# A change to a kernel

A Trainium2 kernel in raw Bass. Each change is traced through the code before it is run; then its result is given, and at the end why.

## The inputs

From the reference program:

~~~python
D_MODEL = 1024
BATCH = 1
SEQ = 512
DEPTH = 1
CHUNK = 64
Q_BLOCK = 128
CONV_DIM = D_MODEL // 2
CONV_WIDTH = 3
N_HEADS = 8
NOPE_DIM = 64
ROPE_DIM = 32
V_DIM = 64
Q_LORA = 384
KV_LORA = 256
ROPE_THETA = 10000.0
D_FF = 2816
PLE_DIM = 256
EPS = 1e-6
QK_DIM = NOPE_DIM + ROPE_DIM
SPLIT_SIZES = (CONV_DIM, CONV_DIM, CONV_DIM, Q_LORA, KV_LORA, ROPE_DIM, D_MODEL, D_MODEL)
N_IN = CONV_DIM * 3 + Q_LORA + KV_LORA + ROPE_DIM + 2 * D_MODEL
DEPTH_2 = 2
N_MIXERS = 3
EXPAND = 2
D_INNER = EXPAND * D_MODEL
GLA_HEADS = 4
GLA_DK = D_MODEL // GLA_HEADS
GLA_DV = D_INNER // GLA_HEADS
GLA_RANK = 16
GLA_GATE_NORM = 16.0
GLA_CHUNK = 64
DSA_HEADS = 16
DSA_HEAD_DIM = D_INNER // DSA_HEADS
IDX_HEADS = 8
IDX_DIM = 64
TOPK_MAX = 256
ATTN_SCALE = DSA_HEAD_DIM ** -0.5
INDEX_SCALE = (IDX_HEADS ** -0.5) * (IDX_DIM ** -0.5)
CONV_WIDTH_2 = 31
ROPE_THETA_2 = 500000.0
DSA_ROT_DIM = DSA_HEAD_DIM // 4
IDX_ROT_DIM = IDX_DIM // 4
ALPHA = (2 * DEPTH_2) ** 0.25
NORM_EPS = 1e-5
def setup_inputs(seed=0):
    out = dict(first_inputs(seed))
    for name, value in second_inputs(seed + 1).items():
        if name != "x":
            out[name + "_2"] = value
    return out
def setup_inputs(seed=0):
    import zlib
    import numpy as np
    out = dict(_drawn_inputs(seed))
    spreads = {}
    factors = {'g_q_lat': 8.0,
     'g_kv_lat': 7.359,
     'b_ffn_conv': 7.149,
     'gla_b_a_2': 7.194,
     'gla_gn_g_2': 8.0}
    for name, (base, spread) in spreads.items():
        noise = np.random.default_rng([zlib.crc32(name.encode()), seed]).standard_normal(out[name].shape)
        drawn = base * np.exp(spread * noise) if base else spread * noise
        out[name] = __import__('jax').numpy.asarray(drawn.astype(out[name].dtype))
    for name, factor in factors.items():
        out[name] = (out[name] * factor).astype(out[name].dtype)
    return out
~~~

## The kernel

This version passes the check below. Parts that the changes do not touch are left out, as marked.

~~~python
import numpy as np
from contextlib import ExitStack
import concourse.bass as bass
from concourse import mybir
F32 = mybir.dt.float32
F32R = mybir.dt.float32r
I32 = mybir.dt.int32
U32 = mybir.dt.uint32
ACT = mybir.ActivationFunctionType
ALU = mybir.AluOpType
P = 128
T = 512
QT = T // P
D = 1024
KD = D // P
CONV = 512
JC = CONV // P
NH, NOPE, ROPE, VD = 8, 64, 32, 64
# ... lines 19 to 21 left out
HJ = JF // 2
# ... lines 23 to 30 left out
DH, DHD = 16, 128
IH, ID = 8, 64
# ... lines 33 to 45 left out
U0 = {}
_n = 0
for _name, _count in STAGES:
    U0[_name] = _n
    _n += _count
LOADS = _n
# ... lines 52 to 58 stand in the diff
    return U0["attn"] + ATTN_UNITS.index(name)
ATTN_PE = [("q", 1), ("s0", 0), ("s1", 0), ("s2", 0), ("s3", 0), ("t1", 0), ("s1", 1), ("s0", 1), ("t0", 0), ("t2", 0), ("s2", 1),
           ("s3", 1), ("t3", 0), ("q", 2), ("o", 0), ("t1", 1), ("t0", 1), ("t3", 1), ("t2", 1), ("o", 1)]
ATTN_ACT = [("qf", 1), ("kh", 1), ("e1", 0), ("e0", 0), ("e2", 0), ("qh", 1), ("n0", 0), ("n1", 0), ("cy0", 0), ("h1", 0), ("h0", 0),
            ("n2", 0), ("e0", 1), ("e1", 1), ("e3", 0), ("h2", 0), ("n3", 0), ("h3", 0), ("n1", 1), ("qf", 2), ("e3", 1), ("chi", 0),
            ("e2", 1), ("n3", 1), ("n0", 1), ("h1", 1), ("oh", 0), ("h0", 1), ("n2", 1), ("kh", 2), ("h3", 1), ("h2", 1), ("qh", 2),
# ... lines 65 to 109 left out
    def __init__(self, sem, names, n=1):
        self.sem, self.names, self.n = sem, names, n
        self.per = len(names)
        self.credit = max(self.per, 1)
        self.total = self.credit + n * self.per
        self.next = 0
    def at(self, name, i=0):
        return i * self.per + (self.credit + self.names.index(name) + 1)
    def done(self, ins, name):
        assert self.names[self.next] == name, (self.names[self.next], name)
        self.next = (self.next + 1) % self.per
        ins.then_inc(self.sem, 1)
# ... lines 122 to 127 left out
def build(nc, ins, out):
    ctx = ExitStack()
    with ctx:
        def sb(name, shape, dt):
            return ctx.enter_context(nc.sbuf_tensor(name, shape, dt))
        def sem(name):
            return ctx.enter_context(nc.semaphore(name))
        raw = sb("raw", [P, RAW, 8 * P], F32)
        w_hi = sb("w_hi", [P, SLOTS, 8, P], F32R)
        w_lo = sb("w_lo", [P, SLOTS, 8, P], F32R)
        op_hi = sb("op_hi", [P, KD, T], F32R)
        op_lo = sb("op_lo", [P, KD, T], F32R)
# ... lines 140 to 145 left out
        fx = sb("fx", [P, 12, T], F32)
        rope_cos = sb("rope_cos", [P, 3, T], F32)
        rope_sin = sb("rope_sin", [P, 3, T], F32)
# ... lines 149 to 151 left out
        ps = [ctx.enter_context(nc.psum_tensor(f"bank{b}", [P, T], F32)) for b in range(8)]
# ... lines 153 to 158 left out
        rs, acc, sq = fx[:, 0, :], fx[:, 1, :], fx[:, 2, :]
        def pair(at, n, x=r2):
# ... lines 161 to 163 left out
        qn_hi, qn_lo = pair(0, 3, area)
        kvn_hi, kvn_lo = pair(6, 2, area)
        aq_hi, aq_lo = pair(10, 1, area)
        ak_hi, ak_lo = pair(12, 2, area)
        ob_hi, ob_lo = pair(0, 4)
        apt_hi, apt_lo = pair(16, 4)
        av_hi, av_lo = pair(24, 4)
        ya_hi, ya_lo = pair(8, 4)
# ... lines 172 to 194 left out
        DSA_TURNED = (5, 6, 2, 5)
# ... lines 196 to 209 left out
        landed = [sem(f"landed{r}") for r in range(RAW)]
        hi_ready = sem("hi_ready")
        split_ready = sem("split_ready")
        unit_done = sem("unit_done")
        gain_in, p_in, pos_in = sem("gain_in"), sem("p_in"), sem("pos_in")
        x_in = [sem(f"x_in{n}") for n in range(KD // 2)]
        cst_in, out_sem = sem("cst_in"), sem("out_sem")
        v_in = sem("v_in")
        pool_held, dve_held = sem("pool_held"), sem("dve_held")
        cleared = sem("cleared")
        S = {}
        def stage(name, n, act, dve, pe):
            S[name] = {"act": Steps(sem(f"act_{name}"), act, n), "dve": Steps(sem(f"dve_{name}"), dve, n),
# ... lines 223 to 236 stand in the diff
        stage("attn", 1,
              ["qf_0", "kh_0"] + [f"vh{t}" for t in V4] + ["qh_0"] + sum([attn_period(ATTN_ACT, p) for p in range(NH // 2)], []),
              ["ct_0", "sw_0", "ss_0", "qc_0", "qa_0", "kl_0"] + [f"vl{t}" for t in V4] + ["ql_0"]
              + sum([attn_period(ATTN_DVE, p) for p in range(NH // 2)], []),
              ["q_0"] + sum([attn_period(ATTN_PE, p) for p in range(NH // 2)], []))
        stage("mix", KD // 2,
              sum([[f"sa{x}", f"sb{x}", f"hi{x}"] for x in "ab"], []),
              sum([[f"{a}{x}" for a in ("ga", "gb", "ma", "mb", "mx", "lo")] for x in "ab"], []), [])
# ... lines 245 to 249 left out
        for half in (0, 1):
# ... lines 251 to 308 left out
        stage("dsa", 1, dsa_act,
              sum([dsa_slot(DSA_DVE, n) + [f"ol_{x}" for x in dsa_late(n - DH + 3)] for n in range(-3, DH)], []) + [x for m in M8 for x in (f"f{m}", f"acc{m}")],
              sum([dsa_slot(DSA_PE, n) for n in range(-2, DH)], []) + [f"y{m}" for m in M8 if m % 2 == 0])
        ln_stage("ln2")
        stage("ple3", KD // 2, [f"g{x}" for x in "ab"], [f"{a}{x}" for x in "ab" for a in ("e", "h")], [])
        ORDER = ["start", "lat", "attn", "mix", "wo", "res1", "up0", "rope", "down0", "up1", "down1", "res2",
                 "ple1", "res3", "gla_a", "gla", "gla_end", "ln1", "ple2", "idx", "dsa", "ln2", "ple3"]
        def enter(eng, who, name, others=("act", "dve", "pe")):
            k = ORDER.index(name)
            if k:
                before = S[ORDER[k - 1]][who]
                eng.wait_ge(before.sem, before.total)
            if who == "pe":
                used = U0[name] if name in U0 else 0
                if used:
                    eng.wait_ge(unit_done, used)
            mine = S[name][who]
            eng.sem_inc(mine.sem, mine.credit)
            for other in others:
                if other != who:
                    eng.wait_ge(S[name][other].sem, S[name][other].credit)
            return S[name]["act"], S[name]["dve"], S[name]["pe"]
        block = ctx.enter_context(nc.Block())
        @block.sync
        def _(sp):
# ... lines 334 to 351 stand in the diff
                if name[0] == "z":
                    load_from(u0 + n, r)
                elif name[0] == "p":
# ... lines 355 to 361 left out
            def load_from(u, r):
                sp.dma_start(raw[:, r, :], ins["weights"][u]).then_inc(landed[r], 16)
            n = LOADS
            load_from(0, 0)
            sp.dma_start(gain[:, :], ins["gains"]).then_inc(gain_in, 16)
            for k in range(KD // 2):
                sp.dma_start(h[:, 2 * k:2 * k + 2], ins["x"][2 * k:2 * k + 2].rearrange("k p t -> p k t")).then_inc(x_in[k], 16)
                if k == 0:
                    load_from(1, 1)
            sp.dma_start(cst[:, :], ins["consts"]).then_inc(cst_in, 16)
            for u in range(2, RAW):
                load_from(u, u)
            for i, name in enumerate(("positions", "positions_2")):
                sp.dma_start(rope_cos[:, i].bitcast(I32), ins[name].broadcast_to([P, T])).then_inc(pos_in, 16)
            first = -(-U0["mix"] // RAW)
            rounds = U0["dsa"] // RAW
            for u in range(RAW, first * RAW):
                sp.wait_ge(split_ready, u - RAW + 1)
# ... lines 380 to 385 left out
            with sp.Fori(first, rounds) as k:
                for r in range(RAW):
                    sp.wait_ge(split_ready, k * RAW + (r - RAW + 1))
                    load(k * RAW + (r - 2), r)
            for u in range(rounds * RAW, n):
                sp.wait_ge(split_ready, u - RAW + 1)
                if U0["dsa"] <= u < U0["ln2"]:
                    load_dsa(u, DSA_UNITS[u - U0["dsa"]], u % RAW)
                else:
                    load_from(u - 2, u % RAW)
            end = S[ORDER[-1]]
            for who in ("act", "dve", "pe"):
                sp.wait_ge(end[who].sem, end[who].total)
            sp.dma_start(out.rearrange("k p t -> p k t"), h).then_inc(out_sem, 16)
# ... lines 400 to 432 stand in the diff
                    split(k * RAW + r, r, True)
            for u in range(rounds * RAW, LOADS):
                pool.wait_ge(landed[u % RAW], 16 * (u // RAW + 1 - missing(u)))
                split(u, u % RAW, True)
        @block.tensor
        def _(pe):
# ... lines 439 to 442 left out
            def blocks(o, s, kbs, xh, xl, stop=True, start=True):
                for n, (kb, k) in enumerate(kbs):
                    mm = split_mm(o, w_hi[:, s, kb], w_lo[:, s, kb], xh[:, k], xl[:, k],
                                  start and n == 0, stop and n == len(kbs) - 1)
                return mm
            def unit(u, parity, bank, xh=op_hi, xl=op_lo):
                pe.wait_ge(split_ready, u + 1)
                blocks(ps[bank][:, :], parity, [(k, k) for k in range(8)], xh, xl).then_inc(unit_done, 1)
            def full_sum(bank, x=acc):
                return pe.matmul(ps[bank][:, :], ones, x, start=True, stop=True)
            def blockwise(u0, before, units=range(4)):
                d = S[before]["dve"]
                for c in units:
                    pe.wait_ge(split_ready, u0 + c + 1)
                    for kk in range(2):
                        k = 2 * c + kk
                        pe.wait_ge(d.sem, d.at(f"lo{k}"))
                        for m in range(4):
                            mm = split_mm(ps[m][:, :], w_hi[:, c % 2, 4 * kk + m], w_lo[:, c % 2, 4 * kk + m],
                                          op_hi[:, k], op_lo[:, k], k == 0, k == KD - 1)
                    mm.then_inc(unit_done, 1)
# ... lines 464 to 471 left out
            unit(u + 4, 0, 5)
            pe.wait_ge(d.sem, d.at("acc2"))
            z.done(full_sum(7), "sum_q")
            unit(u + 5, 1, 6)
            pe.wait_ge(d.sem, d.at("acc4"))
            z.done(full_sum(0, fx[:, 9, :]), "sum_kv")
            lat_d = d
# ... lines 479 to 484 stand in the diff
                    pe.wait_ge(split_ready, u + 1)
                    if n >= 2:
# ... lines 487 to 492 stand in the diff
                if n >= NH:
                    return
                u = attn_unit(f"h{n}")
                pe.wait_ge(split_ready, u + 1)
                if n:
                    pe.wait_ge(d.sem, d.at(f"kl_{n - 1}"))
                z.done(blocks(ps[0][:, :], u % 2, [(k, k) for k in range(3)], qn_hi, qn_lo), f"q_{n}")
            def mla_key(n):
# ... lines 501 to 503 left out
                blocks(ps[0][:, :], attn_unit(f"h{n}") % 2, [(3 + k, k) for k in range(2)], kvn_hi, kvn_lo).then_inc(unit_done, 1)
            def mla_score(q, n):
                pe.wait_ge(d.sem, d.at(f"ql_{n}"))
                pe.wait_ge(d.sem, d.at(f"kl_{n}"))
# ... lines 508 to 514 left out
            def mla_turn(q, n):
# ... lines 516 to 521 left out
                for kt in range(q + 1):
                    mm = pe.transpose(ps[5 + q % 2][:, kt * P:(kt + 1) * P], p[:, kt * P:(kt + 1) * P], ident)
                z.done(mm, f"t{q}_{n}")
            def mla_values(n):
# ... lines 526 to 529 left out
                for kt in range(QT):
                    c = kt * P
                    mm = split_mm(ps[7][:, c:T], av_hi[:, kt, v], av_lo[:, kt, v], apt_hi[:, kt, c:T], apt_lo[:, kt, c:T],
                                  kt == 0, kt == QT - 1)
                z.done(mm, f"o_{n}")
            pe.wait_ge(lat_d.sem, lat_d.at("z2"))
            conv_unit(0, 0, 8)
            conv_unit(1, 0, 8)
            pe.wait_ge(lat_d.sem, lat_d.at("lo2"))
            lat_a = S["lat"]["act"]
            pe.wait_ge(lat_a.sem, lat_a.at("sqrt_kv"))
# ... lines 541 to 556 stand in the diff
                x, y = 2 * p, 2 * p + 1
                c = 3 * p + 2
                mla_query(y)
# ... lines 560 to 589 left out
                mla_turn(3, y)
                conv_unit(c + 2, 4, 5)
                mla_turn(2, y)
# ... lines 593 to 614 stand in the diff
            a, d, z = enter(pe, "pe", "wo", ())
            with pe.Fori(0, KD // 2) as i:
                u = i * 2 + U0["wo"]
                pe.wait_ge(split_ready, u + 1)
                blocks(ps[0][:, :], 0, [(k, k) for k in range(KD - 1)], mix_hi, mix_lo, stop=False)
                pe.wait_ge(mix_d.sem, mix_d.at("lob", mix_last))
                blocks(ps[0][:, :], 0, [(KD - 1, KD - 1)], mix_hi, mix_lo, start=False).then_inc(unit_done, 1)
# ... lines 622 to 624 left out
            def ple_proj(name, k):
                a, d, z = S[name]["act"], S[name]["dve"], S[name]["pe"]
                pe.wait_ge(d.sem, d.at("pl1"))
                for m in range(KD):
                    c = m // 4
                    if m % 4 == 0:
                        pe.wait_ge(split_ready, U0[name] + c + 1)
                    if m >= 4:
                        pe.wait_ge(a.sem, a.at(f"e{m - 4}"))
                    mm = blocks(ps[4 + m % 4][:, :], c % 2, [(2 * (m % 4) + n, n) for n in range(2)], p_hi, p_lo)
                    if m % 4 < 3:
                        z.done(mm, f"e{m}")
                    else:
                        mm.then_inc(unit_done, 1)
# ... lines 639 to 645 left out
            for half in (0, 1):
# ... lines 647 to 661 left out
                pe.wait_ge(up_d.sem, up_d.at("lo", HJ - 2))
                a, d, z = enter(pe, "pe", name, ())
                reader, step = (a, "f") if half == 0 else (a, "sq")
                with pe.Fori(0, 2) as i:
                    for m2 in range(2):
# ... lines 667 to 669 left out
                        for v in range(3):
                            c = 3 * m2 + v
                            pe.wait_ge(split_ready, i * 6 + (U0[name] + c + 1))
                            for kb in range(8):
# ... lines 674 to 678 left out
                                    pe.wait_ge(up_d.sem, up_d.at("lo", HJ - 1))
                                mm = split_mm(ps[2 * m2 + m][:, :], w_hi[:, c % 2, kb], w_lo[:, c % 2, kb],
                                              f_hi[:, k], f_lo[:, k], k == 0, k == HJ - 1)
                            mm.then_inc(unit_done, 1)
# ... lines 683 to 701 left out
            pe.wait_ge(split_ready, u + 6)
            for m in range(KD):
                if m >= 4:
                    pe.wait_ge(d.sem, d.at(f"mn{m - 4}"))
                mm = blocks(ps[4 + (m + 1) % 4][:, :], 1, [(m, 0)], ga_hi, ga_lo)
                if m < KD - 1:
                    z.done(mm, f"a{m}")
                else:
                    mm.then_inc(unit_done, 1)
# ... lines 711 to 714 left out
            def gla_head(name, i, last):
                a, d, z = S[name]["act"], S[name]["dve"], S[name]["pe"]
                base = i * 16 + U0[name]
                def products(b):
                    for j in range(QT):
# ... lines 720 to 724 left out
                        mm = split_mm(ps[bank][:, o:o + n], ks_h[:, t], ks_l[:, t], qj_h[:, q0:q0 + n], qj_l[:, q0:q0 + n],
# ... lines 726 to 729 left out
                for c in range(4):
                    s = c % 2
                    pe.wait_ge(split_ready, base + (c + 1))
                    for t in range(QT):
                        for kk in range(2):
                            k = 2 * c + kk
                            wh = w_hi[:, s, 4 * kk:4 * kk + 4].rearrange("p k n -> p (k n)")
                            wl = w_lo[:, s, 4 * kk:4 * kk + 4].rearrange("p k n -> p (k n)")
                            mm = split_mm(ps[4 + t][:, :], op_hi[:, k, t * P:(t + 1) * P], op_lo[:, k, t * P:(t + 1) * P],
                                          wh, wl, k == 0, k == KD - 1)
                    mm.then_inc(unit_done, 1)
# ... lines 741 to 751 left out
                pe.wait_ge(a.sem, a.at("z3", i))
                pe.wait_ge(d.sem, d.at("atl", i))
                for b in range(4):
                    for j in range(QT):
                        o = GLA_PACK[j]
                        mm = split_mm(ps[b][:, j * P:T], gv_hi[:, j, b * P:(b + 1) * P], gv_lo[:, j, b * P:(b + 1) * P],
# ... lines 758 to 768 left out
                for m in range(KD):
                    c = first + m // 2
                    if m % 2 == 0:
                        pe.wait_ge(split_ready, base + (c + 1))
                    if m >= 4:
                        pe.wait_ge(d.sem, d.at(f"y{m - 4}", i))
                    for k in range(4):
                        if m == 0:
                            pe.wait_ge(d.sem, d.at(f"ol{k}", i))
                        mm = blocks(ps[m % 4][:, :], c % 2, [(4 * (m % 2) + k, k)], go_hi, go_lo, k == 3, k == 0)
                    if m % 2 == 0:
                        z.done(mm, f"y{m}")
                    else:
                        mm.then_inc(unit_done, 1)
# ... lines 783 to 799 left out
            before = S["ple2"]["dve"]
            a, d, z = enter(pe, "pe", "idx", ())
            u = U0["idx"]
            pe.wait_ge(split_ready, u + 1)
            pe.wait_ge(before.sem, before.at("loa", KD // 2 - 1))
            blocks(ps[0][:, :], u % 2, [(k, k) for k in range(KD - 1)], x2_hi, x2_lo, stop=False)
            pe.wait_ge(before.sem, before.at("lob", KD // 2 - 1))
# ... lines 807 to 812 left out
            for n, (name, width) in enumerate((("v", P), ("wi", IH))):
                c = u + 6 + n
                pe.wait_ge(split_ready, c + 1)
                for t in range(QT):
                    for k in range(KD):
                        mm = split_mm(ps[2 + n][:, t * width:(t + 1) * width], x2_hi[:, k, t * P:(t + 1) * P],
                                      x2_lo[:, k, t * P:(t + 1) * P], w_hi[:, c % 2, k, 0:width], w_lo[:, c % 2, k, 0:width],
                                      k == 0, k == KD - 1)
                mm.then_inc(unit_done, 1)
# ... lines 822 to 834 left out
            def dsa_projection(n, first, end):
                if first == 0:
                    pe.wait_ge(split_ready, dsa_unit(f"p{n}") + 1)
                    if n >= 2:
                        pe.wait_ge(a.sem, a.at(f"qf_{n - 2}"))
                mm = blocks(ps[n % 2][:, :], dsa_unit(f"p{n}") % 2, [(k, k) for k in range(first, end)], x2_hi, x2_lo, end == 8, first == 0)
                if end == 8:
                    mm.then_inc(unit_done, 1)
# ... lines 843 to 856 left out
            def dsa_turn(q, n):
# ... lines 858 to 863 left out
                for kt in range(q + 1):
                    mm = pe.transpose(ps[DSA_TURNED[q]][:, kt * P:(kt + 1) * P], p[:, kt * P:(kt + 1) * P], ident)
                z.done(mm, f"t{q}_{n}")
            def dsa_values(n):
# ... lines 868 to 872 left out
                for kt in range(QT):
                    c = kt * P
                    mm = split_mm(ps[7][:, c:T], dv_hi[:, 0, c:c + P], dv_lo[:, 0, c:c + P], dpt_hi[:, kt, c:T], dpt_lo[:, kt, c:T],
                                  kt == 0, kt == QT - 1)
                z.done(mm, f"o_{n}")
            def dsa_out(pair, c, first=0, end=8):
                u = dsa_unit(f"P{pair}c{c}")
                if first == 0:
                    pe.wait_ge(split_ready, u + 1)
                for b in range(first, end):
# ... lines 883 to 893 left out
                    mm = split_mm(ps[bank][:, :], w_hi[:, u % 2, b], w_lo[:, u % 2, b], oz_hi(k), oz_lo(k), k == 0, k == DH - 1)
                    if b == 3 and c == 3:
                        z.done(mm, f"y{2 * pair}")
                if end == 8:
                    mm.then_inc(unit_done, 1)
# ... lines 899 to 945 left out
        def _(act):
            def hi(steps, name, o, i_):
                steps.done(act.activation(o, i_, ACT.Copy), name)
# ... lines 949 to 951 left out
            def load_roots():
                act.activation(st[:, 52 + spare[0]:53 + spare[0]], const("one"), ACT.Sqrt, bias=const("eps"))
                spare[0] += 1
# ... lines 955 to 971 left out
            for m in M8:
                act.wait_ge(x_in[m // 2], 16)
                a.done(act.activation(op_hi[:, m], h[:, m], ACT.Copy, scale=gcol("g_mix_pre", m)), f"hi{m}")
                if m >= 3:
                    act.wait_ge(d.sem, d.at(f"acc{m - 2}"))
                a.done(act.activation(sqs(m) if m else ps[7][:, :], h[:, m], ACT.Square), f"sq{m}")
            act.wait_ge(cst_in, 16)
            load_roots()
# ... lines 980 to 990 stand in the diff
                if b == 4:
# ... lines 992 to 1004 stand in the diff
            a, d, z = enter(act, "act", "attn", ())
            def mla_query_in(n):
                if n >= NH:
# ... lines 1008 to 1012 left out
            def mla_key_high(n):
                if n >= NH:
                    return
                act.wait_ge(unit_done, attn_unit(f"h{n}") + 1)
# ... lines 1017 to 1039 left out
                   ps[5 + q % 2][:, 0:P * (q + 1)].rearrange("p (k t) -> p k t", t=P))
            def mla_out_high(n):
                act.wait_ge(z.sem, z.at(f"o_{n}"))
# ... lines 1043 to 1049 stand in the diff
            for p in range(NH // 2):
                x, y = 2 * p, 2 * p + 1
                mla_query_in(y)
# ... lines 1053 to 1108 left out
            act.wait_ge(z.sem, z.at("sum"))
# ... lines 1110 to 1121 left out
            act.wait_ge(d.sem, d.at("rs"))
            root(a, "sqrt2", rs, 7, D, "eps")
            for half in (0, 1):
# ... lines 1125 to 1141 left out
                    ffn_block(1, 2)
                first = 1 if half else 3
                ffn_block(first - 1, 4)
# ... lines 1145 to 1165 stand in the diff
                                act.wait_ge(d.sem, d.at(f"acc{m - 2}", i))
# ... lines 1167 to 1172 stand in the diff
                for m in M8:
                    i, x = m // 2, "ab"[m % 2]
                    act.wait_ge(unit_done, U0[name] + max(m, 3) + 1)
# ... lines 1176 to 1185 left out
            def residual(name):
                a, d, z = enter(act, "act", name)
                load_roots()
                act.wait_ge(z.sem, z.at("sum"))
# ... lines 1190 to 1210 left out
            for m in M8:
                act.wait_ge(a.sem, a.at(f"ab{m}"))
# ... lines 1213 to 1283 left out
            def layer_norm(name, k):
                a, d, z = enter(act, "act", name)
                split_p(a, k)
                act.wait_ge(z.sem, z.at("sum"))
# ... lines 1288 to 1305 left out
            def copy_out(b):
                act.wait_ge(unit_done, u + b + 1)
                if b >= 2:
                    act.wait_ge(d.sem, d.at(["lo0", "lo1", "lo2", "lo3"][b - 2]))
# ... lines 1310 to 1401 left out
        def _(dve):
# ... lines 1403 to 1406 left out
            def add(steps, name, o, x, y):
# ... lines 1408 to 1410 left out
            def sync(steps, name, i=0):
                dve.wait_ge(steps.sem, steps.at(name, i))
            def at(tile, i):
                return tile[:, bass.ds(i, 1), :].rearrange("p a t -> p (a t)")
# ... lines 1415 to 1424 left out
            def rotate(steps, step, n, i, f, tmp, table, rows, half):
                size = 2 * half
                swap = [(r + half) % size + (r - r % size) if r % 32 < size else r for r in range(32)]
                if step == "sw":
                    dve.sem_inc(dve_held, 1)
                    steps.done(dve.stream_shuffle(tmp[rows, :], f[rows, :], swap), f"sw{n}")
                elif step == "qc":
                    sync(steps, f"sw{n}", i)
                    mul(steps, f"qc{n}", f[rows, :], f[rows, :], rope_cos[rows, table, :])
                elif step == "ss":
                    mul(steps, f"ss{n}", tmp[rows, :], tmp[rows, :], rope_sin[rows, table, :])
# ... lines 1436 to 1442 stand in the diff
                    sync(d, f"ang{n}")
                magic = 1.5 * 2 ** 23
                d.done(dve.tensor_scalar(turns, ang, 1.0 / (2 * np.pi), magic, ALU.mult, ALU.add), "turn")
                sync(d, "turn")
                d.done(dve.tensor_scalar(turns, turns, magic, None, ALU.subtract), "whole")
                sync(d, "whole")
                for n, part in enumerate(TURN):
# ... lines 1450 to 1458 stand in the diff
            a, d, z = enter(dve, "dve", "start")
            sqs = sweep((2, 11))
            for m in M8:
                sync(a, f"hi{m}")
                stt(d, f"lo{m}", op_lo[:, m], h[:, m], gcol("g_mix_pre", m), op_hi[:, m].bitcast(F32), ALU.mult, ALU.subtract)
                if m:
                    sync(a, f"sq{m}")
                    if m > 1:
                        sync(d, f"acc{m - 1}")
                    add(d, f"acc{m}", acc if m == KD - 1 else ps[7][:, :], ps[7][:, :], sqs(m))
            sync(a, "sqrt")
# ... lines 1470 to 1477 stand in the diff
                dve.wait_ge(unit_done, U0["lat"] + max(b, 3) + 1)
                mul(d, f"z{b}" if b < 5 else "kr", lat[:, b] if b < 5 else fx[:, 10, :], ps[b if b < 4 else b + 1][:, :], rs)
# ... lines 1480 to 1489 stand in the diff
            sync(a, "sq4")
            add(d, "acc4", fx[:, 9, :], fx[:, 9, :], fx[:, 2, :])
            def normalised(b):
                stt(d, f"n{b}", lat[:, b], lat[:, b], gcol("g_q_lat", b) if b < 3 else gcol("g_kv_lat", b - 3),
                    fx[:, 8 + (b > 2), :], ALU.mult, ALU.mult)
            def low_part(b):
                sync(a, f"hi{b}")
                o_hi, o_lo = (qn_hi[:, b], qn_lo[:, b]) if b < 3 else (kvn_hi[:, b - 3], kvn_lo[:, b - 3])
# ... lines 1498 to 1551 left out
            def mla_mask(q, n):
# ... lines 1553 to 1555 left out
                dve.sem_inc(dve_held, 1)
# ... lines 1557 to 1572 left out
            def conv_scaled(step, j):
# ... lines 1574 to 1576 left out
                dve.wait_ge(unit_done, attn_unit(f"c{n}") + 1)
# ... lines 1578 to 1693 left out
            for half in (0, 1):
# ... lines 1695 to 1717 left out
                with dve.Fori(0, (HJ - first) // 2) as i:
                    for e in range(2):
                        blk = i * 2 + (first + e)
                        ffn_block(blk, [blk * 2 + (U0[name] + n + 1) for n in range(2)], 4 if e else 6)
# ... lines 1722 to 1728 stand in the diff
                    clear(acc)
                    with dve.Fori(0, 2) as i:
                        for m in range(4):
                            dve.wait_ge(unit_done, i * 6 + (U0[name] + 3 * (m // 2) + 2 + m % 2))
                            fm = at(fbuf, i * 4 + m)
                            add(d, f"f{m}", fm, fm, ps[m][:, :])
                            sync(a, f"sq{m}", i)
# ... lines 1736 to 1786 left out
            def gla_head(name, i, i0, last):
# ... lines 1788 to 1822 left out
                dve.sem_inc(dve_held, 1)
# ... lines 1824 to 1957 left out
            def dsa_mask(q, n):
                sync(z, f"s{q}_{n}")
                bias = fx[:, 3 + q, 0:P * (q + 1)] if q else const("causal")[:, T - P:T]
                dve.sem_inc(dve_held, 1)
# ... lines 1962 to 2027 left out
def weight_units(a):
# ... lines 2029 to 2031 left out
        at = 0
# ... lines 2033 to 2041 left out
        for at, c, n in pieces:
# ... lines 2043 to 2081 left out
    for half in range(2):
        first = half * HJ
# ... lines 2084 to 2089 left out
        down = a["w_ffn_down"][0][half * HJ * P:(half + 1) * HJ * P]
# ... lines 2091 to 2131 left out
    for half, heads in enumerate((range(DH // 2 + 2), range(DH // 2 + 2, DH))):
# ... lines 2133 to 2141 left out
def constants():
# ... lines 2143 to 2156 left out
        half = rot // 2
        inv = (np.float32(1.0) / np.float32(theta) ** (np.arange(half, dtype=np.float32) * np.float32(2.0 / rot))).astype(np.float32)
        f, s = np.zeros(P, np.float32), np.ones(P, np.float32)
        on = r % period < rot
# ... lines 2161 to 2163 left out
    tables = [frequencies(THETA_1, ROPE, 32), frequencies(THETA_2, DHD // 4, 32), frequencies(THETA_2, ID // 4, ID)]
# ... lines 2165 to 2189 left out
~~~

## The check

Each version is built for the chip and then run in the instruction-level simulator with its race detector on. The run must end, and the outputs must be finite and agree with the reference within bounds. A version can fail by a data race, a semaphore race, a deadlock, NaN or inf, wrong values, a read of memory that it has not written, or a refusal by the build. The simulator fills memory that was never written with NaN and refuses most reads of bytes that still belong to an earlier tile. The race detector takes semaphore waits and drains, with what follows from them, as order. Queue order serves between TensorE's matmuls and transposes, except in the row-tile case below; on another engine it does not order a compute instruction's write after an earlier compute instruction's read, whatever the distance. It also counts as data races, when nothing orders them, two engines on one PSUM bank and 32-partition quadrant, reads included; two matmuls from different row tiles of one tiling mode into one bank and quadrant; and two Pool instructions in which different Q7 cores both read or both write the same 16 partitions, the cores being counted from each operand's start partition. A wait on an engine's compute instruction covers its earlier compute instructions. Most reads of SBUF or PSUM bytes last written under another tensor's name are refused, padding included.

## Change 1, to the kernel above

~~~diff
--- before.py
+++ after.py
@@ -52,7 +52,7 @@
 UNITS = LOADS - 2
 RAW = 4
 SLOTS = 2
-ATTN_UNITS = ["c0", "c1", "h0", "V", "none"] + [x for p in range(NH // 2) for x in (
+ATTN_UNITS = ["c0", "c1", "h0", "V0", "V1"] + [x for p in range(NH // 2) for x in (
     f"h{2 * p + 1}", f"c{3 * p + 2}", f"c{3 * p + 3}", f"h{2 * p + 2}", f"c{3 * p + 4}")
     if int(x[1:]) < (NH if x[0] == "h" else 3 * JC)]
 def attn_unit(name):
@@ -223,14 +223,14 @@
                        "pe": Steps(sem(f"pe_{name}"), pe, n)}
         M8 = range(KD)
         stage("start", 1,
-              [f"{a}{m}" for m in M8 for a in ("hi", "sq")] + ["sqrt", "sin", "abs", "cos"],
+              [f"{a}{m}" for m in M8 for a in ("hi", "sq")] + ["sqrt", "sin", "abs"],
               [f"{a}{m}" for m in M8 for a in ("lo", "acc") if (a, m) != ("acc", 0)]
-              + ["rs", "pos", "ang0", "turn", "whole", "red1", "red2", "red3", "clip", "quarter", "sin0"],
+              + ["rs", "pos", "ang0", "turn", "whole", "red1", "red2", "red3", "clip"],
               ["sum"])
         LB = range(5)
         stage("lat", 1,
-              [f"sq{b}" for b in LB] + ["sqrt_q", "sqrt_kv"] + [f"hi{b}" for b in LB] + ["k0h", "k1h"],
-              ["z0", "z1", "z2", "acc1", "acc2", "z3", "z4", "acc4", "rs_q", "n0", "n1", "lo0", "n2", "lo1", "lo2"]
+              [f"sq{b}" for b in LB] + ["cos", "sqrt_q", "hi0", "hi1", "hi2", "sqrt_kv", "hi3", "hi4", "k0h", "k1h"],
+              ["z0", "z1", "z2", "quarter", "acc1", "sin0", "acc2", "z3", "z4", "acc4", "rs_q", "n0", "n1", "lo0", "n2", "lo1", "lo2"]
               + ["rs_kv", "n3", "n4", "lo3", "lo4", "rs2", "kr", "swap", "swap_sin", "kr_cos", "kr_rot", "k0l", "k1l"],
               ["sum_q", "sum_kv"])
         V4 = range(QT)
@@ -334,18 +334,14 @@
             def load(u, r):
                 sp.dma_start(raw[:, r, :], ins["weights"][bass.ds(u, 1)].rearrange("a p n -> (a p) n")).then_inc(landed[r], 16)
             def load_attn(name, r):
-                if name == "none":
-                    return
-                if name != "V":
+                if name[0] != "V":
                     n = int(name[1:])
                     load_from(U0["attn"] + n + (NH if name[0] == "c" else 0), r)
                     return
                 heads = ins["weights"][U0["attn"]:U0["attn"] + NH].rearrange("(a b) p n -> p b a n", b=2)
-                for k in range(2):
-                    for b in range(2):
-                        o = (3 + k) * P + b * VD
-                        sp.dma_start(raw[:, r, k * T:(k + 1) * T].rearrange("p (a b n) -> p b a n", b=2, n=VD)[:, b],
-                                     heads[:, b, :, o:o + VD]).then_inc(v_in, 16)
+                for b in range(2):
+                    o = (3 + int(name[1])) * P + b * VD
+                    sp.dma_start(raw[:, r, 0:T].rearrange("p (a b n) -> p b a n", b=2, n=VD)[:, b], heads[:, b, :, o:o + VD]).then_inc(v_in, 16)
             def load_dsa(u, name, r):
                 n = int(name[1:].partition("c")[0])
                 u0 = U0["dsa"] - 2
@@ -400,33 +396,28 @@
             sp.wait_ge(out_sem, 16)
         @block.gpsimd
         def _(pool):
-            value, none = attn_unit("V"), attn_unit("none")
+            values = [attn_unit("V0"), attn_unit("V1")]
             def missing(u):
-                return sum(x % RAW == u % RAW and u > x for x in (value, none))
-            def split(u, r, free):
+                return sum(x % RAW == u % RAW and u > x for x in values)
+            def split(u, r, free, w=8 * P):
                 s = r % SLOTS
                 if free:
                     pool.wait_ge(unit_done, u - (SLOTS - 1))
-                hi = w_hi[:, s].rearrange("p k n -> p (k n)")
-                lo = w_lo[:, s].rearrange("p k n -> p (k n)")
+                hi = w_hi[:, s].rearrange("p k n -> p (k n)")[:, 0:w]
+                lo = w_lo[:, s].rearrange("p k n -> p (k n)")[:, 0:w]
                 pool.sem_inc(pool_held, 1)
-                pool.tensor_scalar(hi, raw[:, r, :], 1.0, 0.0, ALU.mult, ALU.add).then_inc(hi_ready, 1)
+                pool.tensor_scalar(hi, raw[:, r, 0:w], 1.0, 0.0, ALU.mult, ALU.add).then_inc(hi_ready, 1)
                 pool.wait_ge(hi_ready, u + 1)
-                pool.tensor_tensor(lo, raw[:, r, :], hi.bitcast(F32), ALU.subtract).then_inc(split_ready, 1)
+                pool.tensor_tensor(lo, raw[:, r, 0:w], hi.bitcast(F32), ALU.subtract).then_inc(split_ready, 1)
             first, rounds = -(-U0["mix"] // RAW), LOADS // RAW
             for u in range(first * RAW):
                 r = u % RAW
-                if u == none:
-                    pool.wait_ge(unit_done, u - (SLOTS - 1))
-                    pool.wait_ge(split_ready, u)
-                    pool.sem_inc(hi_ready, 1)
-                    pool.sem_inc(split_ready, 1)
-                    continue
-                if u == value:
-                    pool.wait_ge(v_in, 64)
+                if u in values:
+                    pool.wait_ge(v_in, 32 * (values.index(u) + 1))
+                    split(u, r, True, T)
                 else:
                     pool.wait_ge(landed[r], 16 * (u // RAW + 1 - missing(u)))
-                split(u, r, u >= SLOTS)
+                    split(u, r, u >= SLOTS)
             with pool.Fori(first, rounds) as k:
                 for r in range(RAW):
                     pool.wait_ge(landed[r], k * 16 + (16 - 16 * missing(first * RAW + r)))
@@ -479,6 +470,7 @@
             a, d, z = enter(pe, "pe", "attn", ())
             def conv_unit(n, first, end):
                 if n >= 3 * JC:
+                    mix_gate(n - 3 * JC, first, end)
                     return
                 u = attn_unit(f"c{n}")
                 if first == 0:
@@ -487,6 +479,17 @@
                         j, part = divmod(n - 2, 3)
                         pe.wait_ge(d.sem, d.at(f"{('ct', 'cc', 'cb')[part]}_{j}"))
                 mm = blocks(ps[1 + n % 2][:, :], u % 2, [(k, k) for k in range(first, end)], op_hi, op_lo, end == 8, first == 0)
+                if end == 8:
+                    mm.then_inc(unit_done, 1)
+            def mix_gate(n, first, end):
+                u = U0["mix"] + n
+                if first == 0:
+                    pe.wait_ge(split_ready, u + 1)
+                    if n == 0:
+                        pe.wait_ge(d.sem, d.at(f"kl_{NH - 1}"))
+                    else:
+                        pe.wait_ge(d.sem, d.at(f"cb_{JC - 1}"))
+                mm = blocks(ps[n][:, :], u % 2, [(k, k) for k in range(first, end)], op_hi, op_lo, end == 8, first == 0)
                 if end == 8:
                     mm.then_inc(unit_done, 1)
             def mla_query(n):
@@ -541,16 +544,14 @@
             mla_query(0)
             pe.wait_ge(lat_d.sem, lat_d.at("lo4"))
             mla_key(0)
-            u = attn_unit("V")
-            pe.wait_ge(split_ready, u + 1)
             pe.wait_ge(lat_d.sem, lat_d.at("kr"))
-            for t in range(QT):
-                for k in range(2):
-                    wh, wl = [w[:, u % 2, 4 * k:4 * k + 4].rearrange("p k n -> p (k n)") for w in (w_hi, w_lo)]
+            for k in range(2):
+                u = attn_unit(f"V{k}")
+                pe.wait_ge(split_ready, u + 1)
+                wh, wl = [w[:, u % 2, 0:4].rearrange("p k n -> p (k n)") for w in (w_hi, w_lo)]
+                for t in range(QT):
                     mm = split_mm(ps[3 + t][:, :], kvn_hi[:, k, t * P:(t + 1) * P], kvn_lo[:, k, t * P:(t + 1) * P], wh, wl, k == 0, k == 1)
-            mm.then_inc(unit_done, 1)
-            pe.wait_ge(unit_done, u + 1)
-            pe.sem_inc(unit_done, 1)
+                mm.then_inc(unit_done, 1)
             pe.wait_ge(d.sem, d.at(f"vl{QT - 1}"))
             pe.wait_ge(lat_d.sem, lat_d.at("k1l"))
             for p in range(NH // 2):
@@ -593,22 +594,25 @@
                 conv_unit(c + 2, 5, 8)
                 mla_values(y)
             attn_d = d
-            pe.wait_ge(attn_d.sem, attn_d.at(f"cb_{JC - 1}"))
             a, d, z = enter(pe, "pe", "mix", ())
-            with pe.Fori(0, KD // 2) as i:
-                for mm_, x in enumerate("ab"):
-                    u = i * 6 + (U0["mix"] + 3 * mm_)
-                    s = mm_ % 2
-                    if mm_:
+            def mix_pair(i, gated):
+                for m in range(2):
+                    u = i * 6 + (U0["mix"] + 3 * m)
+                    s = m % 2
+                    if m:
                         pe.wait_ge(d.sem, d.at("mbb", i - 1))
-                    unit(u, s, 4 * mm_)
-                    unit(u + 1, 1 - s, 4 * mm_ + 1)
+                    if m or not gated:
+                        unit(u, s, 4 * m)
+                        unit(u + 1, 1 - s, 4 * m + 1)
                     pe.wait_ge(split_ready, u + 3)
-                    if mm_ == 0:
+                    if gated and m == 0:
                         pe.wait_ge(attn_d.sem, attn_d.at(f"clo_{JC - 1}"))
-                    blocks(ps[4 * mm_ + 2][:, :], s, [(k, k) for k in range(4)], ya_hi, ya_lo)
-                    blocks(ps[4 * mm_ + 3][:, :], s, [(4 + k, k) for k in range(4)], ob_hi, ob_lo).then_inc(unit_done, 1)
+                    blocks(ps[4 * m + 2][:, :], s, [(k, k) for k in range(4)], ya_hi, ya_lo)
+                    blocks(ps[4 * m + 3][:, :], s, [(4 + k, k) for k in range(4)], ob_hi, ob_lo).then_inc(unit_done, 1)
                 pe.wait_ge(d.sem, d.at("mba", i))
+            mix_pair(0, True)
+            with pe.Fori(1, KD // 2) as i:
+                mix_pair(i, False)
             mix_d = S["mix"]["dve"]
             mix_last = KD // 2 - 1
             pe.wait_ge(mix_d.sem, mix_d.at("loa", mix_last))
@@ -980,11 +984,8 @@
             act.wait_ge(z.sem, z.at("sum"))
             root(a, "sqrt", rs, 4, D, "eps")
             act.wait_ge(d.sem, d.at("clip"))
-            a.done(act.activation(rope_sin[:, 0, :], fx[:, 3, :], ACT.Sin), "sin")
-            a.done(act.activation(fx[:, 6, :], fx[:, 3, :], ACT.Abs), "abs")
-            act.wait_ge(d.sem, d.at("quarter"))
-            a.done(act.activation(rope_cos[:, 0, :], fx[:, 6, :], ACT.Sin), "cos")
-            load_roots()
+            a.done(act.activation(rope_sin[:, 0, :], fx[:, 9, :], ACT.Sin), "sin")
+            a.done(act.activation(fx[:, 10, :], fx[:, 9, :], ACT.Abs), "abs")
             a, d, z = enter(act, "act", "lat", ())
             for b in LB:
                 act.wait_ge(d.sem, d.at(f"z{b}"))
@@ -992,13 +993,20 @@
                     act.wait_ge(d.sem, d.at("acc2"))
                 o = (ps[7][:, :], fx[:, 2, :], fx[:, 11, :], fx[:, 9, :], fx[:, 2, :])[b]
                 a.done(act.activation(o, fx[:, 3 + b, :], ACT.Square), f"sq{b}")
+            act.wait_ge(d.sem, d.at("quarter"))
+            a.done(act.activation(rope_cos[:, 0, :], fx[:, 10, :], ACT.Sin), "cos")
+            load_roots()
+            def latent_high(b):
+                act.wait_ge(d.sem, d.at(f"n{b}"))
+                hi(a, f"hi{b}", qn_hi[:, b] if b < 3 else kvn_hi[:, b - 3], fx[:, 3 + b, :])
             act.wait_ge(z.sem, z.at("sum_q"))
             root(a, "sqrt_q", fx[:, 8, :], 7, QL, "eps")
+            for b in LB[:3]:
+                latent_high(b)
             act.wait_ge(z.sem, z.at("sum_kv"))
             root(a, "sqrt_kv", fx[:, 9, :], 0, KVL, "eps")
-            for b in LB:
-                act.wait_ge(d.sem, d.at(f"n{b}"))
-                hi(a, f"hi{b}", qn_hi[:, b] if b < 3 else kvn_hi[:, b - 3], fx[:, 3 + b, :])
+            for b in LB[3:]:
+                latent_high(b)
             act.wait_ge(d.sem, d.at("kr_rot"))
             hi(a, "k0h", ak_hi[0:64, 0], fx[0:64, 10, :])
             hi(a, "k1h", ak_hi[64:128, 1], fx[64:128, 10, :])
@@ -1043,7 +1051,7 @@
                 hi(a, f"oh_{n}", ob_hi[orows[n % 2], n // 2], ps[7][orows[n % 2], :])
             mla_query_in(0)
             mla_key_high(0)
-            act.wait_ge(unit_done, attn_unit("V") + 1)
+            act.wait_ge(unit_done, attn_unit("V1") + 1)
             for t in range(QT):
                 hi(a, f"vh{t}", av_hi[:, t], ps[3 + t][:, :])
             mla_query_high(0)
@@ -1145,21 +1153,24 @@
                 with act.Fori(0, (HJ - first) // 2) as i:
                     for e in range(2):
                         ffn_block(i * 2 + (first + e), 4 if e else 6)
+                name = f"down{half}"
                 if half == 0:
-                    a, d, z = enter(act, "act", "rope", ())
-                    act.wait_ge(d.sem, d.at("clip"))
-                    a.done(act.activation(rope_sin[:, 1:3, :], fx[:, 7:9, :], ACT.Sin), "sin")
-                    a.done(act.activation(fx[:, 9:11, :], fx[:, 7:9, :], ACT.Abs), "abs")
-                    act.wait_ge(d.sem, d.at("quarter"))
-                    a.done(act.activation(rope_cos[:, 1:3, :], fx[:, 9:11, :], ACT.Sin), "cos")
-                name = f"down{half}"
-                a, d, z = enter(act, "act", name)
-                with act.Fori(0, 2) as i:
+                    enter(act, "act", "rope", ())
+                a, d, z = enter(act, "act", name, () if half == 0 else ("act", "dve", "pe"))
+                def down_half(i):
                     for m in range(4):
                         fm = fbuf[:, bass.ds(i * 4 + m, 1), :].rearrange("p a t -> p (a t)")
                         if half == 0:
                             act.wait_ge(unit_done, i * 6 + (U0[name] + 3 * (m // 2) + 2 + m % 2))
                             a.done(act.activation(fm, ps[m][:, :], ACT.Copy), f"f{m}")
+                            if i == 0 and m == 2:
+                                ra, rd = S["rope"]["act"], S["rope"]["dve"]
+                                act.wait_ge(rd.sem, rd.at("clip"))
+                                ra.done(act.activation(rope_sin[:, 1:3, :], fx[:, 7:9, :], ACT.Sin), "sin")
+                                ra.done(act.activation(fx[:, 9:11, :], fx[:, 7:9, :], ACT.Abs), "abs")
+                            elif i == 0 and m == 3:
+                                act.wait_ge(rd.sem, rd.at("quarter"))
+                                ra.done(act.activation(rope_cos[:, 1:3, :], fx[:, 9:11, :], ACT.Sin), "cos")
                         else:
                             act.wait_ge(d.sem, d.at(f"f{m}", i))
                             if m >= 2:
@@ -1167,6 +1178,12 @@
                             else:
                                 act.wait_ge(d.sem, d.at(f"acc{m + 2}", i - 1))
                             a.done(act.activation(sqs(m), fm, ACT.Square), f"sq{m}")
+                if half:
+                    with act.Fori(0, 2) as i:
+                        down_half(i)
+                else:
+                    for i in range(2):
+                        down_half(i)
             def ple_gate(k):
                 name = f"ple{k}"
                 a, d, z = enter(act, "act", name, ())
@@ -1436,7 +1453,7 @@
                 else:
                     sync(steps, f"ss{n}", i)
                     add(steps, f"qa{n}", f[rows, :], f[rows, :], tmp[rows, :])
-            def angles(a, d, ang, turns, pos, tables):
+            def angles(d, ang, turns, pos, tables):
                 sync(d, "pos")
                 for n, t in enumerate(tables):
                     d.done(dve.tensor_scalar(ang[:, n], pos, const("inv_freq")[:, t:t + 1], None, ALU.mult), f"ang{n}")
@@ -1450,9 +1467,10 @@
                     stt(d, f"red{n + 1}", ang, turns, -part, ang, ALU.mult, ALU.add)
                     sync(d, f"red{n + 1}")
                 d.done(dve.tensor_scalar(ang, ang, PI, -PI, ALU.min, ALU.max), "clip")
+            def quarter(a, d, turns):
                 sync(a, "abs")
                 d.done(dve.tensor_scalar(turns, turns, -1.0, np.pi / 2, ALU.mult, ALU.add), "quarter")
-                sync(a, "sin")
+            def signed(d, tables):
                 for n, t in enumerate(tables):
                     d.done(dve.tensor_scalar(rope_sin[:, t, :], rope_sin[:, t, :], const("sign")[:, t:t + 1], None, ALU.mult), f"sin{n}")
             dve.wait_ge(gain_in, 16)
@@ -1470,8 +1488,8 @@
             d.done(dve.reciprocal(rs, rs), "rs")
             dve.wait_ge(cst_in, 16)
             dve.wait_ge(pos_in, 32)
-            d.done(dve.tensor_copy(fx[:, 6, :], rope_cos[:, 0].bitcast(I32)), "pos")
-            angles(a, d, fx[:, 3:4, :], fx[:, 6:7, :], fx[:, 6, :], [0])
+            d.done(dve.tensor_copy(fx[:, 10, :], rope_cos[:, 0].bitcast(I32)), "pos")
+            angles(d, fx[:, 9:10, :], fx[:, 10:11, :], fx[:, 10, :], [0])
             a, d, z = enter(dve, "dve", "lat", ())
             lat = fx[:, 3:8, :]
             def scaled(b):
@@ -1480,10 +1498,12 @@
             sync(S["start"]["dve"], "rs")
             for b in LB[:3]:
                 scaled(b)
+            quarter(S["start"]["act"], d, fx[:, 10:11, :])
             for b in (1, 2):
                 sync(a, f"sq{b}")
                 if b == 2:
                     sync(d, "acc1")
+                    signed(d, [0])
                 add(d, f"acc{b}", acc if b == 2 else ps[7][:, :], ps[7][:, :], fx[:, (2, 11)[b - 1], :])
             scaled(3)
             scaled(4)
@@ -1722,7 +1742,10 @@
                 if half == 0:
                     a, d, z = enter(dve, "dve", "rope", ())
                     d.done(dve.tensor_copy(fx[:, 3, :], rope_cos[:, 1].bitcast(I32)), "pos")
-                    angles(a, d, fx[:, 7:9, :], fx[:, 9:11, :], fx[:, 3, :], [1, 2])
+                    angles(d, fx[:, 7:9, :], fx[:, 9:11, :], fx[:, 3, :], [1, 2])
+                    quarter(a, d, fx[:, 9:11, :])
+                    sync(a, "sin")
+                    signed(d, [1, 2])
                 name = f"down{half}"
                 a, d, z = enter(dve, "dve", name)
                 if half:
~~~

### Trace

1. The hunks, in order.
   - `ATTN_UNITS`: "V","none" becomes "V0","V1"; the unit count is unchanged.
   - Stage lists: "cos" moves from start to lat on act; "quarter" and "sin0" move to lat on dve.
   - `load_attn`: two DMAs per V unit into `raw[:, r, 0:T]`, semaphore `v_in`.
   - Pool: `split` gains a width `w`; waits on `v_in` at 32 and 64.
   - PE: `mix_gate` writes banks 0 and 1; the V loop becomes two units on banks 3-6; `mix_pair(0, True)` is peeled and the Fori starts at 1.
   - ACT start/lat: angles move to fx 9 and 10, cos comes later, the latent highs are split around `sqrt_kv`. The attn wait is on V1.
   - ACT down0: the rope sines move inside `down_half`; `enter` for down0 gets `()`.
   - DVE: `angles` is cut into `angles`, `quarter` and `signed`.

2. Step-name order. `done` asserts the printed order. ACT lat emits sq0..sq4, cos, sqrt_q, hi0..hi2, sqrt_kv, hi3, hi4, k0h, k1h, which equals the list. DVE lat emits z0, z1, z2, quarter, acc1, sin0, acc2, z3, z4, acc4, which also equals it. No assertion fires here.

3. fx 9 and 10 in start/lat.
   - `turn` overwrites fx 10, which holds `pos`. `sync(d, f"ang{n}")` lies between, so the read has ended.
   - ACT reads fx 9 in sin and abs, and sq3 later writes fx 9 on the same engine. The lat `enter` makes ACT wait on its own start total, which covers abs.
   - `quarter` on DVE waits for "abs" of start, which also covers "sin". `signed(d, [0])` therefore scales rope_sin table 0 after its write.
   - `kr` writes fx 10 after cos has read it: DVE waited on `hi0` for lo0, and hi0 follows cos on ACT. Ordered.

4. Can the lat reordering lock up? sq4 waits for acc2; acc2 needs sq2 and quarter; quarter needs only abs. hi0..hi2 need n0..n2, which need rs_q, which needs sqrt_q. rs_kv comes after lo2, and sqrt_kv after hi2. PE waits for lo2 and then sqrt_kv. The chain runs forward with no cycle.

5. V units. Each DMA moves a=4, n=64 for one b, and 4·2·64 = 512 = T, which fits. `split(u, r, True, T)` fills four of the eight 128-column blocks, and PE reads `w[:, u % 2, 0:4]`, so only written bytes are read. k=0 starts banks 3..6 and k=1 accumulates. Each unit increments `unit_done` once, replacing the former `sem_inc`, and ACT waits for V1+1. The counts agree.

6. Is `pool.wait_ge(v_in, 32 * (values.index(u) + 1))` sound? Let V0 be unit v. SP issues V0's DMAs after split_ready reaches v-3 and V1's after v-2. Pool has units v-2 and v-1 still to split before it waits for 32, so all four DMAs can be in flight by then. The Trainium skill's DMA page says in-flight DMAs sharing a semaphore can satisfy an intermediate count before the earlier one has landed, and that the issuing queue gives no completion order. One V1 DMA plus one V0 DMA gives 32 while half of V0 is outstanding. The old wait for 64 took the total and had no such gap. `x_in` uses a semaphore per transfer. This is a real semaphore hazard; whether it shows depends on how the detector treats one queue.

7. Mix gates. In the last period p=3, c=11, so c+1=12 and c+2=13 become gates 0 and 1. Gate 0 writes bank 0, last used by heads, after waiting for `kl_7`. Gate 1 writes bank 1, last used by conv unit 10; its wait for `cb_3` is the wait unit 3p+4 has in earlier periods. The scheduling of `kl_7` against conv c+1 lies partly in omitted lines, so nothing is claimed there. In `mix_pair(0, True)` bank 2 follows the same `cb_3` wait, and ya is protected by `clo_3`. At m=1, `at("mbb", -1)` is 12+9+1-12 = 10, which the credit of 12 meets. The Fori continues at i=1.

8. The rope move on ACT. Before, ACT ran `enter` for rope, then sin, abs, cos, then `enter` for down0. Now it runs `enter(act, "act", "rope", ())` and at once `a, d, z = enter(act, "act", name, () if half == 0 else ...)` with name "down0". What does the second `enter` wait for? It executes `before = S[ORDER[k - 1]][who]` and `eng.wait_ge(before.sem, before.total)`. `ORDER` reads "up0", "rope", "down0", so before is the ACT step counter of rope. The `others` argument affects only the later loop; `()` does not remove this wait.

9. The numbers. The rope stage line is omitted, but `ra.done` with sin, abs and cos asserts those names, and the old code emitted exactly these three. With per = 3 and n = 1, credit = 3 and total = 3 + 3 = 6. Entering rope gives `eng.sem_inc(mine.sem, mine.credit)`, value 3. The other three increments are attached to the sin, abs and cos activations, which now sit inside `down_half(0)`, after the wait for 6. They are on the same ACT queue, behind that wait.

10. Can another engine raise act_rope? Increments come from `enter` with who "act" and from `done` on that object; DVE and PE increment their own semaphores in S["rope"]. No printed line gives the missing 3. ACT therefore stops at value 3. DVE reaches `quarter` in rope and waits for "abs" for ever. PE's down0 product needs ACT to drain banks, and SP waits for the end. This holds on every schedule.

11. The rest of that hunk. If reached, `i == 0 and m == 2` would wait for rope's clip and emit sin and abs; m == 3 emits cos after quarter. The Python loop with i in 0, 1 keeps these to one trip, and `ra` and `rd` are bound at m == 2 before m == 3 uses them. The inner order is consistent; the fault is only the entry wait.

12. Weighing. Two faults stand. The shared `v_in` count at 32 comes earlier in time, but its effect depends on completion order and on the detector. The ACT wait for rope's total before issuing rope's own steps is certain on every schedule. The forecast is that the run stops with ACT stuck entering down0; a semaphore-race report on `v_in` is the alternative.

Verdict before the run: it deadlocks (chance of passing: 3 in 100).

### Result

The version failed with a semaphore race.

~~~text
SemaphoreRace: Pool (I-337) waits for semaphore $116 v_in >= 32, which can be met by SP (I-76) (incremented it to 16), SP (I-77) (incremented it to 32) and also by SP (I-79) (incremented it to 48), SP (I-80) (incremented it to 64): on hardware the wait may pass after either.
~~~

## Trying a fix

Step 6 found the reported race: SP's (I-76), (I-77), (I-79) and (I-80) all raise `v_in`, and Pool's (I-337) wait for 32 cannot tell them apart. One repair is one semaphore per V unit, each awaited at its full 32. Steps 8 to 10's `down0` deadlock also needs mending.

~~~diff
--- before.py
+++ after.py
@@ -215,5 +215,5 @@
         x_in = [sem(f"x_in{n}") for n in range(KD // 2)]
         cst_in, out_sem = sem("cst_in"), sem("out_sem")
-        v_in = sem("v_in")
+        v_in = [sem(f"v_in{k}") for k in range(2)]
         pool_held, dve_held = sem("pool_held"), sem("dve_held")
         cleared = sem("cleared")
@@ -342,5 +342,5 @@
                 for b in range(2):
                     o = (3 + int(name[1])) * P + b * VD
-                    sp.dma_start(raw[:, r, 0:T].rearrange("p (a b n) -> p b a n", b=2, n=VD)[:, b], heads[:, b, :, o:o + VD]).then_inc(v_in, 16)
+                    sp.dma_start(raw[:, r, 0:T].rearrange("p (a b n) -> p b a n", b=2, n=VD)[:, b], heads[:, b, :, o:o + VD]).then_inc(v_in[int(name[1])], 16)
             def load_dsa(u, name, r):
                 n = int(name[1:].partition("c")[0])
@@ -414,5 +414,5 @@
                 r = u % RAW
                 if u in values:
-                    pool.wait_ge(v_in, 32 * (values.index(u) + 1))
+                    pool.wait_ge(v_in[values.index(u)], 32)
                     split(u, r, True, T)
                 else:
@@ -1157,5 +1157,8 @@
                 if half == 0:
                     enter(act, "act", "rope", ())
-                a, d, z = enter(act, "act", name, () if half == 0 else ("act", "dve", "pe"))
+                    a, d, z = [S[name][who] for who in ("act", "dve", "pe")]
+                    act.sem_inc(a.sem, a.credit)
+                else:
+                    a, d, z = enter(act, "act", name)
                 def down_half(i):
                     for m in range(4):
@@ -1747,4 +1750,5 @@
                     sync(a, "sin")
                     signed(d, [1, 2])
+                    sync(a, "cos")
                 name = f"down{half}"
                 a, d, z = enter(dve, "dve", name)
~~~

Each V semaphore ends at 32, so both of its transfers must land. ACT gives the `down0` credit without waiting for rope's total, so sin, abs and cos can follow inside `down_half(0)`. That credit no longer proves cos has finished; DVE's wait for "cos" restores this before it leaves rope. The risks are one extra semaphore, `fbuf` written earlier than DVE's `down0` credit, and left-out lines that relied on the former entry order. Chance of passing: 77 in 100.

The patched version passed the check.

The run confirms that the patched version passes, though it was not run on a chip. The two `v_in` semaphores cure the reported race. No run had the race mended and the `down0` entry left as it was, so that hunk is not proven alone, nor is DVE's wait for "cos". Whether that wait is needed rests on left-out lines. It puts DVE behind ACT's first `f0` to `f3`.

## Why change 1 failed

The rule is on the Trainium skill's DMA page: in-flight DMAs that share a semaphore can fill an intermediate count, and an issuing queue gives no completion order. Before the change, V was one unit and its wait took the full count, so no partial count was read. A chip can be harmed: Pool could split V0 before one half has landed, and so read the bytes of the unit that held that `raw` slot before.

The trace in hindsight. Step 12 went wrong. Step 6 had reached the cause ("One V1 DMA plus one V0 DMA gives 32"), but step 12 ranked it second because "its effect depends on completion order and on the detector". The stated check fails a version by a semaphore race in its own right, and the V0 wait stands in attn, long before down0.

The deadlock of steps 8 to 10 follows from the printed code: `before = S[ORDER[k - 1]][who]` makes ACT wait for rope's total, 6 if the left-out stage line holds three ACT steps, before its own sin, abs and cos. The patched version does not have it: for half 0 ACT raises down0's credit without that wait. No run shows the failing version hanging there, since the race was reported first and both places were mended in one patch.

To carry over. When a wait takes only part of the count that several DMAs give one semaphore, check that each DMA it does not count is ordered after the wait, or after the completion of the DMAs it counts. If neither holds, the wait races, because the order of issue does not give the order of completion; a semaphore for each part, awaited at its full count, removes the race.
